# A change to a kernel

A Trainium2 kernel in Tile. Each change is traced through the code before it is run; then its result is given, and at the end why.

## The inputs

From the reference program:

~~~python
D_MODEL = 1024
BATCH = 1
SEQ = 512
DEPTH = 1
POOL_WINDOWS = (2, 4, 8, 16)
POOL_GROUPS = len(POOL_WINDOWS)
POOL_GROUP_W = 128
POOL_W = POOL_GROUPS * POOL_GROUP_W
N_HEADS = 8
HEAD_DIM = 64
N_KV_GROUPS = 2
HEADS_PER_GROUP = N_HEADS // N_KV_GROUPS
ATTN_W = N_HEADS * HEAD_DIM
KV_W = N_KV_GROUPS * HEAD_DIM
N_KV_SLOTS = 6
N_NSA_BRANCHES = 3
CMP_BLOCK = 32
CMP_STRIDE = 16
CMP_HIDDEN = 128
SEL_BLOCK = 64
N_SELECT = 16
WINDOW = 512
QUERY_CHUNK = 16
ROPE_THETA = 500000.0
ROT_DIM = HEAD_DIM // 4
N_MERGE = 2
D_FF = 2816
CONV_WIDTH = 3
IN_W = POOL_W + ATTN_W + N_KV_SLOTS * KV_W + N_HEADS * N_NSA_BRANCHES + N_MERGE * D_MODEL
RMS_EPS = 1e-6
NEG_INF = -1e30
SEL_FORCE = 1e9
kernel_name = "hybrid_pool_nsa_convffn"
_drawn_inputs = setup_inputs
def setup_inputs(seed: int = 0) -> dict:
    key = jax.random.key(seed)
    ks = jax.random.split(key, 20)
    f32 = jnp.float32
    def nrm(k, shape, s):
        return jax.random.normal(k, shape, f32) * s
    x = jax.random.normal(ks[0], (BATCH, SEQ, D_MODEL), f32)
    offsets = jax.random.randint(ks[1], (BATCH, 1), 0, 4096, dtype=jnp.int32)
    positions = (jnp.arange(SEQ, dtype=jnp.int32)[None, :] + offsets).astype(jnp.int32)
    return {
        "x": x,
        "positions": positions,
        "mix_norm_g": 1.0 + nrm(ks[2], (DEPTH, D_MODEL), 0.05),
        "w_in": nrm(ks[3], (DEPTH, D_MODEL, IN_W), D_MODEL ** -0.5),
        "q_norm_g": 1.0 + nrm(ks[4], (DEPTH, HEAD_DIM), 0.05),
        "k_norm_g": 1.0 + nrm(ks[5], (DEPTH, 3, HEAD_DIM), 0.05),
        "cmp_pe": nrm(ks[6], (DEPTH, 2, CMP_BLOCK, HEAD_DIM), 0.1),
        "cmp_w1": nrm(ks[7], (DEPTH, 2, CMP_BLOCK, HEAD_DIM, CMP_HIDDEN), (CMP_BLOCK * HEAD_DIM) ** -0.5),
        "cmp_w2": nrm(ks[8], (DEPTH, 2, CMP_HIDDEN, HEAD_DIM), CMP_HIDDEN ** -0.5),
        "pool_w": nrm(ks[9], (DEPTH, POOL_GROUPS, POOL_GROUP_W, POOL_GROUP_W), POOL_GROUP_W ** -0.5),
        "pool_scale": 1.0 + nrm(ks[10], (DEPTH, POOL_W), 0.1),
        "w_pool_out": nrm(ks[11], (DEPTH, POOL_W, D_MODEL), POOL_W ** -0.5),
        "w_nsa_out": nrm(ks[12], (DEPTH, ATTN_W, D_MODEL), ATTN_W ** -0.5),
        "w_out": nrm(ks[13], (DEPTH, D_MODEL, D_MODEL), D_MODEL ** -0.5),
        "ffn_norm_g": 1.0 + nrm(ks[14], (DEPTH, D_MODEL), 0.05),
        "w_up": nrm(ks[15], (DEPTH, D_MODEL, 2 * D_FF), D_MODEL ** -0.5),
        "conv_w": nrm(ks[16], (DEPTH, CONV_WIDTH, D_FF), CONV_WIDTH ** -0.5),
        "conv_b": nrm(ks[17], (DEPTH, D_FF), 0.01),
        "w_down": nrm(ks[18], (DEPTH, D_FF, D_MODEL), D_FF ** -0.5),
    }
def setup_inputs(seed=0):
    import zlib
    import numpy as np
    out = dict(_drawn_inputs(seed))
    spreads = {}
    factors = {'q_norm_g': 8.0, 'k_norm_g': 8.0, 'cmp_pe': 4.043, 'conv_b': 8.0}
    for name, (base, spread) in spreads.items():
        noise = np.random.default_rng([zlib.crc32(name.encode()), seed]).standard_normal(out[name].shape)
        drawn = base * np.exp(spread * noise) if base else spread * noise
        out[name] = jnp.asarray(drawn.astype(out[name].dtype))
    for name, factor in factors.items():
        out[name] = (out[name] * factor).astype(out[name].dtype)
    return out
~~~

## The kernel

This version passes the check below. Parts that the changes do not touch are left out, as marked.

~~~python
import math
from contextlib import ExitStack
import concourse.bass as bass
import concourse.tile as tile
from concourse import mybir
from concourse._compat import with_exitstack
F32 = mybir.dt.float32
F32R = mybir.dt.float32r
I32 = mybir.dt.int32
AF = mybir.ActivationFunctionType
ALU = mybir.AluOpType
AX = mybir.AxisListType.X
P = 128
T = 512
NT = 4
D = 1024
KD = 8
H = 8
DH = 64
NB = 31
FF = 2816
KF = 22
EPS = 1e-6
BIG = 1e30
INV = [1.0, 0.1939227432012558, 0.03760603070259094, 0.007292664609849453,
       0.0014142135623842478, 0.00027424818836152554, 5.3182957344688475e-05,
       1.0313385246263351e-05]
MAGIC = 12582912.0
TWO_PI_1 = 6.28125
TWO_PI_2 = 0.0019350051879882812
TWO_PI_3 = 3.019916e-07
PAR = {}
# ... lines 33 to 37 left out
NPAR = _o
CST = {}
# ... lines 40 to 43 left out
NCST = _o
@with_exitstack
def hybrid_layer(ctx: ExitStack, tc: tile.TileContext, xT, pos, par, cst, poolw, w1, wa, wb, wf,
                 wpo, wno, wout, wup, wdn, out):
    nc = tc.nc
    PE, ACT, DVE, POOL, SP = nc.tensor, nc.scalar, nc.vector, nc.gpsimd, nc.sync
    const = ctx.enter_context(tc.tile_pool(name="const", bufs=1))
    wpool = ctx.enter_context(tc.tile_pool(name="wpool", bufs=2))
    pages = ctx.enter_context(tc.tile_pool(name="pages", bufs=71))
    psmm = ctx.enter_context(tc.tile_pool(name="psmm", bufs=2, space=bass.MemoryType.PSUM,
                                          reuse_waits="tile"))
    ctx.enter_context(tc.manual_schedule())
    def page(name, shape=(P, T), dt=F32):
        return pages.tile(list(shape), dt, name=name, tag="pg")
    def f32(ap):
        return ap.bitcast(F32)
    chunks, place, loaded = [], {}, {}
    state = {"dma": 0, "split": 0}
    RAW = 3
    def add_chunk(key, ap, width, lo_engine="v"):
        place[key] = len(chunks)
        chunks.append((ap, width, lo_engine))
    def load_to(n):
        while state["dma"] < min(n, len(chunks)):
            i = state["dma"]
            ap, width, _ = chunks[i]
            raw = wpool.tile([P, 1120], F32, name="wraw", bufs=RAW)
            SP.dma_start(raw[:, :width], ap)
            loaded[i] = [raw]
            state["dma"] += 1
    def split_to(n):
        while state["split"] < min(n, len(chunks)):
            i = state["split"]
            load_to(i + 1)
            _, width, lo_engine = chunks[i]
            raw = loaded[i][0]
            hi = wpool.tile([P, 1120], F32R, name="whi")
            lo = wpool.tile([P, 1120], F32R, name="wlo")
            ACT.activation(hi[:, :width], raw[:, :width], AF.Copy)
            eng = DVE if lo_engine == "v" else POOL
            eng.tensor_sub(lo[:, :width], raw[:, :width], f32(hi[:, :width]))
            loaded[i] = [None, hi, lo]
            state["split"] += 1
    def weights(key):
        i = place[key]
        split_to(i + 2)
        load_to(i + 2 + RAW)
        return loaded[i][1], loaded[i][2]
    for k in range(KD):
        add_chunk(("a", k), wa[k], 768)
    for c in range(2):
        add_chunk(("b", c), wb[c].rearrange("p k n -> p (k n)"), 1120)
    NAMES = ["kc", "vc"] + [("u", i) for i in range(4)]
    for i, n in enumerate(NAMES):
        add_chunk(n, wf[i].rearrange("p k n -> p (k n)"), 1024)
    for f in range(8):
        add_chunk(("gp", f), wf[6 + f].rearrange("p k n -> p (k n)"), 1024, "p")
        if f % 2 == 0:
            add_chunk(("po", f // 2), wpo[f // 2].rearrange("p a k n -> p (a k n)"), 1024, "p")
    for f in range(8):
        add_chunk(("gn", f), wf[14 + f].rearrange("p k n -> p (k n)"), 1024, "p")
    for f in range(4):
        add_chunk(("no", f), wno[f].rearrange("p a k n -> p (a k n)"), 1024)
    for f in range(8):
        add_chunk(("out", f), wout[f].rearrange("p k n -> p (k n)"), 1024)
    for f in range(KF):
        add_chunk(("upg", f), wup[f, 0].rearrange("p k n -> p (k n)"), 1024)
        add_chunk(("upv", f), wup[f, 1].rearrange("p k n -> p (k n)"), 1024)
    for f in range(8):
        for c, (k0, k1) in enumerate(((0, 8), (8, 16), (16, 22))):
            add_chunk(("dn", f, c), wdn[f, :, k0:k1, :].rearrange("p k n -> p (k n)"), (k1 - k0) * P)
    def mm3_steps(ps, wh, wl, xh, xl, k0, k1, koff=0, nk=None):
        nk = k1 if nk is None else nk
        for k in range(k0, k1):
            a, b = wh[:, (k - koff) * P:(k - koff + 1) * P], wl[:, (k - koff) * P:(k - koff + 1) * P]
            PE.matmul(ps, a, xh[k], start=(k == 0), stop=False)
            PE.matmul(ps, a, xl[k], start=False, stop=False)
            PE.matmul(ps, b, xh[k], start=False, stop=(k == nk - 1))
            yield 3
    def mm3(*a, **kw):
        for _ in mm3_steps(*a, **kw):
            pass
    fill_queue, credit = [], [0.0]
    def fill(n):
        credit[0] += n
        while credit[0] > 0 and fill_queue:
            try:
                credit[0] -= next(fill_queue[0])
            except StopIteration:
                fill_queue.pop(0)
        if not fill_queue:
            credit[0] = 0.0
    def rsqrt(dst, v, tmp):
        s = [v.shape[0]] + list(v.shape[1:])
        y, a = dst, tmp
        DVE.tensor_copy(a, v.bitcast(I32))
        DVE.tensor_scalar(y.bitcast(I32), a, -0.5, 1597463007.0, op0=ALU.mult, op1=ALU.add)
        for _ in range(3):
            DVE.scalar_tensor_tensor(a, y, -0.5, y, op0=ALU.mult, op1=ALU.mult)
            DVE.tensor_mul(a, a, v)
            DVE.scalar_tensor_tensor(y, a, 1.5, y, op0=ALU.add, op1=ALU.mult)
    cs = const.tile([P, NCST], F32, name="cs")
    pr = const.tile([P, NPAR], F32, name="pr")
    ps_i = const.tile([P, 5], I32, name="ps_i")
    ACT.dma_start(pr, par)
    ACT.dma_start(cs, cst)
    ACT.dma_start(ps_i, pos)
    def C(n):
        return cs[:, CST[n][0]:CST[n][1]]
    def R(n):
        return pr[:, PAR[n][0]:PAR[n][1]]
    ident = C("ident")
    mask = C("mask").rearrange("p (a b) -> p a b", a=NT)
    cmask = C("cmask").rearrange("p (a b) -> p a b", a=NT)
    recip = C("recip").rearrange("p (a b) -> p a b", a=NT)
    ng = R("ng").rearrange("p (a b) -> p a b", a=4)
    convw = R("convw").rearrange("p (a b) -> p a b", a=KF)
    pe = R("pe").rearrange("p (a b) -> p a b", a=2)
    w2 = R("w2").rearrange("p (a b) -> p a b", a=2)
    ones = const.tile([P, P], F32, name="ones")
    POOL.memset(ones, 1.0)
    xr, xh, xl = [None] * KD, [None] * KD, [None] * KD
    acc = page("acc")
    def load_x(k):
        xr[k] = page("xr")
        SP.dma_start(xr[k], xT[k])
    load_x(0)
    load_to(1)
    load_x(1)
    load_to(2)
    lp = ctx.enter_context(tc.tile_pool(name="lp", bufs=1))
    early = ctx.enter_context(ExitStack())
    ep = early.enter_context(tc.tile_pool(name="early", bufs=1))
    pse = ctx.enter_context(ExitStack())
    psa = pse.enter_context(tc.tile_pool(name="psa", bufs=1, space=bass.MemoryType.PSUM,
                                         reuse_waits="tile"))
    psq = [psa.tile([P, 512], F32, name=f"psq{t}") for t in range(NT)]
    psk = [psa.tile([P, 2, 256], F32, name=f"psk{t}") for t in range(2)]
    posf = ep.tile([P, 5], F32, name="posf")
    DVE.tensor_copy(posf, ps_i)
    ang = ep.tile([P, 8, 5, 8], F32, name="ang")
    A, KQ, KH, KL = (ang[:, i] for i in range(4))
    inv = C("inv")
    DVE.tensor_mul(A, posf[:, :, None].to_broadcast([P, 5, 8]), inv[:, None, :].to_broadcast([P, 5, 8]))
    DVE.tensor_scalar(KQ, A, 1.0 / (2.0 * math.pi), MAGIC, op0=ALU.mult, op1=ALU.add)
    DVE.tensor_scalar_add(KQ, KQ, -MAGIC)
    DVE.tensor_scalar(KH, KQ, MAGIC * 4096.0, -MAGIC * 4096.0, op0=ALU.add, op1=ALU.add)
    DVE.tensor_sub(KL, KQ, KH)
    for c in (TWO_PI_1, TWO_PI_2, TWO_PI_3):
        for kk in (KH, KL):
            DVE.scalar_tensor_tensor(A, kk, -c, A, op0=ALU.mult, op1=ALU.add)
    lim = 3.1415925
    DVE.tensor_scalar(A, A, lim, -lim, op0=ALU.min, op1=ALU.max)
    rope = const.tile([P, 2, 5, 2, 8], F32, name="rope")
    ACT.activation(rope[:, 1, :, 1], A, AF.Sin)
    DVE.scalar_tensor_tensor(KQ, A, -1.0, A, op0=ALU.mult, op1=ALU.max)
    DVE.tensor_scalar(KQ, KQ, -1.0, math.pi / 2, op0=ALU.mult, op1=ALU.add)
    ACT.activation(rope[:, 0, :, 0], KQ, AF.Sin)
    DVE.tensor_copy(rope[:, 0, :, 1], rope[:, 0, :, 0])
    DVE.tensor_scalar_mul(rope[:, 1, :, 0], rope[:, 1, :, 1], -1.0)
    gq = ep.tile([P, DH], F32, name="gq")
    DVE.tensor_scalar_mul(gq, ng[:, 0], -0.125)
    mixg = R("mixg")
    for k in range(KD):
        if k >= 1 and k + 1 < KD:
            load_x(k + 1)
        xh[k] = page("xh", dt=F32R)
        xl[k] = page("xl", dt=F32R)
        ACT.activation(xh[k], xr[k], AF.Copy, scale=mixg[:, k:k + 1])
        DVE.scalar_tensor_tensor(xl[k], xr[k], mixg[:, k:k + 1], f32(xh[k]), op0=ALU.mult,
                                 op1=ALU.subtract)
        split_to(k + 1)
        load_to(k + 3)
        if k == 0:
            ACT.activation(acc, xr[k], AF.Square)
        else:
            sq = page("sq")
            ACT.activation(sq, xr[k], AF.Square)
            POOL.tensor_add(acc, acc, sq)
        _, wh, wl = loaded[place["a", k]]
        for a, b, s, e in ((xh, wh, k == 0, False), (xl, wh, False, False), (xh, wl, False, k == KD - 1)):
            for t in range(NT):
                st = a[k][:, t * P:(t + 1) * P]
                PE.matmul(psq[t], st, b[:, 0:512], start=s, stop=e)
                PE.matmul(psk[t // 2][:, t % 2], st, b[:, 512:768], start=s and t % 2 == 0, stop=e,
                          skip_group_check=True)
    weights(("b", 0))
    small = ep.tile([P, 6, 48], F32, name="small")
    rstd = const.tile([P, NT], F32, name="rstd")
    def norm_rstd(acc_tile, dst, pool):
        pt = pool.tile([P, 512], F32, name="mm")
        for t in range(NT):
            PE.matmul(pt[:, t:t + 1], acc_tile[:, t * P:(t + 1) * P], ones[:, 0:1], start=True, stop=True)
        v = const.tile([P, 2, NT], F32, name="nrv")
        DVE.tensor_scalar(v[:, 0], pt[:, 0:NT], 1.0 / D, EPS, op0=ALU.mult, op1=ALU.add)
        rsqrt(dst, v[:, 0], v[:, 1])
    def bcast_rstd(col, dst, pool):
        dg = page("diag", (P, NT, P))
        for t in range(NT):
            DVE.tensor_scalar_mul(dg[:, t], ident, col[:, t:t + 1])
        pt = pool.tile([P, 512], F32, name="mm")
        for t in range(NT):
            PE.matmul(pt[:, t * P:(t + 1) * P], ones, dg[:, t], start=True, stop=True)
        ACT.activation(dst, pt, AF.Copy)
    norm_rstd(acc, rstd, psmm)
    rhalf = const.tile([P, NT], F32, name="rhalf")
    DVE.tensor_scalar_mul(rhalf, rstd, 0.5)
    rb = const.tile([P, T], F32, name="rb")
    qk, ss = [None] * NT, small[:, 0].rearrange("p (t h) -> p t h", t=NT)
    def qk_out(t):
        x = ep.tile([P, 12, DH], F32, name=f"qk{t}")
        qk[t] = x
        xf = x.rearrange("p h d -> p (h d)")
        ACT.activation(xf[:, 0:512], psq[t], AF.Copy, scale=rstd[:, t:t + 1])
        ACT.activation(xf[:, 512:768], psk[t // 2][:, t % 2], AF.Copy, scale=rstd[:, t:t + 1])
        s = ep.tile([P, 12, DH], F32, name="sqk")
        ACT.activation(s, x, AF.Square)
        DVE.tensor_reduce(ss[:, t], s, axis=AX, op=ALU.add)
    vv, gates = [None] * NT, const.tile([P, NT, 24], F32, name="gates")
    pb = {}
    def proj_b(t):
        pt = psmm.tile([P, 512], F32, name="mm")
        pb[t] = pt
        for k in range(KD):
            wh, wl = (w[:, (k % 4) * 280:(k % 4 + 1) * 280] for w in loaded[place["b", k // 4]][1:])
            tk = slice(t * P, (t + 1) * P)
            PE.matmul(pt[:, :280], xh[k][:, tk], wh, start=(k == 0), stop=False)
            PE.matmul(pt[:, :280], xh[k][:, tk], wl, start=False, stop=False)
            PE.matmul(pt[:, :280], xl[k][:, tk], wh, start=False, stop=(k == KD - 1))
    def proj_b_out(t):
        pt = pb[t]
        v = page("vv", (P, 4, 2, DH), F32R)
        pv = pt[:, 0:256].rearrange("p (a d) -> p a d", a=4)
        ACT.activation(v[:, :, 0], pv, AF.Copy, scale=rstd[:, t:t + 1])
        DVE.scalar_tensor_tensor(v[:, :, 1], pv, rstd[:, t:t + 1], f32(v[:, :, 0]), op0=ALU.mult,
                                 op1=ALU.subtract)
        ACT.activation(gates[:, t], pt[:, 256:280], AF.Tanh, scale=rhalf[:, t:t + 1])
        vv[t] = v
    def rope_on(x, tmp, idx, n):
        np_ = x.shape[0]
        ct = rope[:np_, 0, idx].rearrange("p a b -> p (a b)")
        for o, i in ((0, 1), (1, 0)):
            DVE.tensor_mul(tmp[:, :, o * 8:(o + 1) * 8], x[:, :, i * 8:(i + 1) * 8],
                           rope[:np_, 1, idx, o][:, None, :].to_broadcast([np_, n, 8]))
        DVE.tensor_mul(x[:, :, 0:16], x[:, :, 0:16], ct[:, None, :].to_broadcast([np_, n, 16]))
        DVE.tensor_add(x[:, :, 0:16], x[:, :, 0:16], tmp)
    var, rs, tmp48 = small[:, 1], small[:, 2], small[:, 3]
    rs_t = rs.rearrange("p (t h) -> p t h", t=NT)
    QT = {}
    KT = {}
    split_q = {}
    def qk_norm(t):
        x = qk[t]
        DVE.tensor_mul(x, x, rs_t[:, t][:, :, None].to_broadcast([P, 12, DH]))
        POOL.tensor_mul(x[:, 8:12].rearrange("p (b g) d -> p b g d", b=2),
                        x[:, 8:12].rearrange("p (b g) d -> p b g d", b=2),
                        ng[:, 2:4][:, :, None, :].to_broadcast([P, 2, 2, DH]))
        DVE.tensor_mul(x[:, 0:8], x[:, 0:8], gq[:, None, :].to_broadcast([P, 8, DH]))
        tmp = ep.tile([P, 12, 16], F32, name="rt", bufs=2)
        rope_on(x, tmp, t, 12)
        qs = [page("qs", (P, 4, 2, DH), F32R) for _ in range(2)]
        ks = [page("ks", (P, 4, 2, DH), F32R) for _ in range(2)]
        for g in range(2):
            xg = x[:, 4 * g:4 * g + 4]
            ACT.activation(qs[g][:, :, 0], xg, AF.Copy)
            DVE.tensor_sub(qs[g][:, :, 1], xg, f32(qs[g][:, :, 0]))
        kx = x[:, 8:12][:, :, None, :].to_broadcast([P, 4, 2, DH])
        ACT.activation(ks[0], kx, AF.Copy)
        DVE.tensor_sub(ks[1], kx, f32(ks[0]))
        split_q[t] = (qs, ks)
    def qk_transpose(t):
        qs, ks = split_q[t]
        for g in range(2):
            pt = psl.tile([P, 4, P], F32, name="tr")
            for i in range(4):
                PE.transpose(pt[:, i], f32(qs[g][:, i].rearrange("p a d -> p (a d)")), ident)
            QT[g, t] = page("qt", (P, 4, P), F32R)
            ACT.activation(QT[g, t], pt, AF.Copy)
        for s in range(2):
            pt = psl.tile([P, 2, 2, P], F32, name="tr")
            for g in range(2):
                for b in range(2):
                    PE.transpose(pt[:, g, b], f32(ks[s][:, 2 * b + g].rearrange("p a d -> p (a d)")), ident)
            KT[s, t] = page("kt", (P, 2, 2, P), F32R)
            ACT.activation(KT[s, t], pt, AF.Copy)
    w1t = []
    for i in range(2):
        w = [page("w1") for _ in range(4)]
        for j in range(4):
            SP.dma_start(w[j].rearrange("p (a b) -> p a b", a=4), w1[i, :, 4 * j:4 * j + 4])
        w1t.append(w)
    pw = page("pw", (P, 4, P))
    SP.dma_start(pw, poolw)
    def feature_tile(key):
        wh, wl = weights(key)
        pt = psmm.tile([P, 512], F32, name="mm")
        yield from mm3_steps(pt, wh, wl, xh, xl, 0, KD)
        return pt
    KC = {}
    def cmp_in(i, key):
        pt = yield from feature_tile(key)
        kc = page("kc", (P, 2, 256))
        for g in range(2):
            for par_ in range(2):
                DVE.tensor_mul(kc[par_ * 64:(par_ + 1) * 64, g],
                               pt[g * 64:(g + 1) * 64, par_::2], rb[g * 64:(g + 1) * 64, par_::2])
        KC[i] = kc
    UB = [page("ypl%d" % i, dt=F32R) for i in range(8)]
# ... lines 352 to 354 left out
    def pool_in(gi):
        w = 2 << gi
        pt = yield from feature_tile(("u", gi))
        u = page("u")
        DVE.tensor_mul(u, pt, rb)
        src = u
        for lvl in range(gi + 1):
            sh = 1 << lvl
            dst = page("ps")
            POOL.tensor_copy(dst[:, 0:sh], src[:, 0:sh])
            POOL.tensor_add(dst[:, sh:], src[:, sh:], src[:, :T - sh])
            src = dst
        m = page("pm")
        DVE.scalar_tensor_tensor(m[:, w:], src[:, w:], 1.0 / w, u[:, w:], op0=ALU.mult, op1=ALU.subtract)
        DVE.tensor_mul(m[:, 0:w], src[:, 0:w], recip[:, gi, 0:w])
        DVE.tensor_sub(m[:, 0:w], m[:, 0:w], u[:, 0:w])
        hi, lo = page("pmh", dt=F32R), page("pml", dt=F32R)
        ACT.activation(hi, m, AF.Copy)
        DVE.tensor_sub(lo, m, f32(hi))
        pooled[gi] = (hi, lo)
    pscale = R("pscale")
    def pool_mix(gi):
        if gi == 0:
            ACT.activation(pwh, pw, AF.Copy)
            DVE.tensor_sub(pwl, pw, f32(pwh))
        hi, lo = pooled[gi]
        pt = psmm.tile([P, 512], F32, name="mm")
        PE.matmul(pt, pwh[:, gi], hi, start=True, stop=False)
        PE.matmul(pt, pwh[:, gi], lo, start=False, stop=False)
        PE.matmul(pt, pwl[:, gi], hi, start=False, stop=True)
        ACT.activation(yph[gi], pt, AF.Copy, scale=pscale[:, gi:gi + 1])
        DVE.scalar_tensor_tensor(ypl[gi], pt, pscale[:, gi:gi + 1], f32(yph[gi]), op0=ALU.mult,
                                 op1=ALU.subtract)
        yield 3
    gpy, thn = [None] * 8, [None] * 8
    def gate_tile(key):
        pt = yield from feature_tile(key)
        t = page("th")
        DVE.tensor_mul(t, pt, rb)
        ACT.activation(t, t, AF.Tanh, scale=0.5)
        return t
    def pool_gate(f):
        gpy[f] = yield from gate_tile(("gp", f))
    def pool_out(f):
        wh, wl = weights(("po", f // 2))
        o = (f % 2) * 512
        pt = psmm.tile([P, 512], F32, name="mm")
        yield from mm3_steps(pt, wh[:, o:o + 512], wl[:, o:o + 512], yph, ypl, 0, 4)
        DVE.scalar_tensor_tensor(gpy[f], gpy[f], 1.0, pt, op0=ALU.add, op1=ALU.mult)
    def nsa_gate(f):
        thn[f] = yield from gate_tile(("gn", f))
    proj_b(0)
    bcast_rstd(rstd, rb, psmm)
    qk_out(0)
    qk_out(1)
    proj_b_out(0)
    proj_b(1)
    qk_out(2)
    qk_out(3)
    pse.close()
    psl = ctx.enter_context(ExitStack())
    late_ps = psl
    psl = late_ps.enter_context(tc.tile_pool(name="psl", bufs=2, space=bass.MemoryType.PSUM,
                                             reuse_waits="tile"))
    DVE.tensor_scalar(var, small[:, 0], 1.0 / DH, EPS, op0=ALU.mult, op1=ALU.add)
    rsqrt(rs, var, tmp48)
    proj_b_out(1)
    qk_norm(0)
    proj_b(2)
    proj_b_out(2)
    proj_b(3)
    proj_b_out(3)
    DVE.tensor_scalar(gates, gates, 1.0, 0.5, op0=ALU.add, op1=ALU.mult)
    kcT = lp.tile([P, 2, 64], F32R, name="kcT")
    vst = lp.tile([96, 2, DH], F32R, name="vst")
    chid, kcs = {}, []
    def compress(i):
        pt = psl.tile([P, 512], F32, name="tr")
        for l in range(16):
            PE.matmul(pt[:, 128:129], w1t[i][l // 4][:, (l % 4) * P:(l % 4 + 1) * P], pe[:, i, l:l + 1],
                      start=(l == 0), stop=(l == 15))
        for l in range(16):
            PE.matmul(pt[:, 0:62], w1t[i][l // 4][:, (l % 4) * P:(l % 4 + 1) * P],
                      KC[i][:, :, l:l + 8 * (NB - 1) + 1:8],
                      start=(l == 0), stop=(l == 15))
        b = lp.tile([P, 2], F32, name="cb", bufs=2)
        DVE.tensor_copy(b[:, 0:1], pt[:, 128:129])
        DVE.tensor_scalar_mul(b[:, 1:2], pt[:, 128:129], 0.5)
        ph = pt[:, 0:62].rearrange("p (g n) -> p g n", g=2)
        hid = lp.tile([P, 2, 32], F32, name="hid", bufs=2)
        th = lp.tile([P, 2, NB], F32, name="hth", bufs=2)
        z = lp.tile([P, 2, NB], F32, name="hz", bufs=2)
        DVE.memset(hid, 0.0)
        ACT.activation(th, ph, AF.Tanh, bias=b[:, 1:2], scale=0.5)
        DVE.tensor_scalar_add(z, ph, b[:, 0:1])
        DVE.scalar_tensor_tensor(hid[:, :, 0:NB], th, 1.0, z, op0=ALU.add, op1=ALU.mult)
        chid[i] = hid
    def compress_out(i):
        pk = psl.tile([P, 512], F32, name="tr")
        PE.matmul(pk[0:64, 0:64], chid[i].rearrange("p g n -> p (g n)"), w2[:, i], start=True, stop=True)
        return pk
    def compress_k():
        pk = compress_out(0)
        x = lp.tile([64, 1, DH], F32, name="kcx")
        DVE.tensor_scalar_mul(x[:, 0], pk[0:64, 0:64], 0.5)
        sq = lp.tile([64, DH], F32, name="kcs")
        sm = lp.tile([64, 4], F32, name="kcm")
        DVE.tensor_mul(sq, x[:, 0], x[:, 0])
        DVE.tensor_reduce(sm[:, 0:1], sq, axis=AX, op=ALU.add)
        DVE.tensor_scalar(sm[:, 1:2], sm[:, 0:1], 1.0 / DH, EPS, op0=ALU.mult, op1=ALU.add)
        rsqrt(sm[:, 2:3], sm[:, 1:2], sm[:, 3:4])
        DVE.scalar_tensor_tensor(x[:, 0], x[:, 0], sm[:, 2:3], ng[0:64, 1], op0=ALU.mult, op1=ALU.mult)
        tmp = lp.tile([64, 1, 16], F32, name="kct")
        rope_on(x, tmp, 4, 1)
        ks = lp.tile([64, 2, 2, DH], F32R, name="kcsp")
        kx = x.to_broadcast([64, 2, DH])
        ACT.activation(ks[:, 0], kx, AF.Copy)
        DVE.tensor_sub(ks[:, 1], kx, f32(ks[:, 0]))
        kcs.append(ks)
    def compress_kt():
        ks = kcs[0]
        pt = psl.tile([P, 512], F32, name="tr")
        for s in range(2):
            PE.transpose(pt[:, s * 64:(s + 1) * 64], f32(ks[:, s].rearrange("p a d -> p (a d)")),
                         ident[0:64, 0:64])
        ACT.activation(kcT, pt[:, 0:128].rearrange("p (a b) -> p a b", a=2), AF.Copy)
    def compress_v():
        pk = compress_out(1)
        for g in range(2):
            src = pk[g * 32:(g + 1) * 32, 0:64]
            for s in range(2):
                ACT.activation(vst[s * 32:(s + 1) * 32, g], src, AF.Copy, scale=0.5)
            DVE.scalar_tensor_tensor(vst[64:96, g], src, 0.5, f32(vst[g * 32:(g + 1) * 32, g]),
                                     op0=ALU.mult, op1=ALU.subtract)
# ... lines 489 to 491 left out
    def cmp_scores(i):
        pt = psl.tile([P, 8, 32], F32, name="tr", padded_shape=[P, 16, 32])
        for h in range(H):
            g, hh = divmod(h, 4)
            for s in range(2):
                PE.matmul(pt[:, h], QT[g, i][:, hh], kcT[:, s, g * 32:(g + 1) * 32], start=(s == 0),
                          stop=(s == 1))
        e = page("ce", (P, 8, 32))
        sm = lp.tile([P, 3, 8], F32, name="csm", bufs=2)
        DVE.tensor_add(e, pt, cmask[:, i][:, None, :].to_broadcast([P, 8, 32]))
        DVE.tensor_reduce(sm[:, 0], e, axis=AX, op=ALU.min)
        DVE.tensor_sub(e, e, sm[:, 0][:, :, None].to_broadcast([P, 8, 32]))
        ACT.activation(e, e, AF.Exp, scale=-1.0)
        DVE.tensor_reduce(sm[:, 1], e, axis=AX, op=ALU.add)
        DVE.reciprocal(sm[:, 2], sm[:, 1])
        DVE.scalar_tensor_tensor(sm[:, 2], sm[:, 2], valid[:, i:i + 1], gates[:, i, 0::3],
                                 op0=ALU.mult, op1=ALU.mult)
        DVE.tensor_mul(e, e, sm[:, 2][:, :, None].to_broadcast([P, 8, 32]))
        st = late.tile([P, 8, 3, 32], F32R, name="cst")
        ACT.activation(st[:, :, 0], e, AF.Copy)
        ACT.activation(st[:, :, 2], e, AF.Copy)
        DVE.tensor_sub(st[:, :, 1], e, f32(st[:, :, 0]))
        cps[i] = st
    def cmp_transpose(i):
        for g in range(2):
            pt = psl.tile([P, 4, P], F32, name="tr")
            for hh in range(4):
                PE.transpose(pt[0:96, hh], f32(cps[i][:, 4 * g + hh].rearrange("p a n -> p (a n)")), ident)
            ACT.activation(PTc[g][:, :, i * P:(i + 1) * P], pt[0:96], AF.Copy)
# ... lines 521 to 523 left out
    def scores(h, i):
        g, hh = divmod(h, 4)
        n = i + 1
        ps = psl.tile([P, 4, 2, P], F32, name="sc", bufs=1)
        for j in range(n):
            for s in range(2):
                PE.matmul(ps[:, j], QT[g, i][:, hh], KT[s, j][:, g], start=(s == 0 and j % 2 == 0),
                          stop=(s == 1), skip_group_check=True)
        sm = lp.tile([P, 4, 2], F32, name="asm", bufs=4)
        if n > 2:
            pp = [page("pp")[:, :n * P].rearrange("p (j k) -> p j k", k=P) for _ in range(2)]
        else:
            x = page("pp").rearrange("p (b j k) -> p b j k", b=2, k=P)
            pp = [x[:, b, :n] for b in range(2)]
        for b in range(2):
            DVE.tensor_tensor_reduce(out=pp[b], in0=ps[:, 0:n, b], in1=mask[:, NT - n:NT], scale=1.0,
                                     scalar=3.0e38, op0=ALU.add, op1=ALU.min, accum_out=sm[:, 0, b:b + 1])
        for b in range(2):
            ACT.activation(pp[b], pp[b], AF.Exp, bias=sm[:, 0, b:b + 1], scale=-1.0,
                           accum_out=sm[:, 1, b:b + 1])
        DVE.reciprocal(sm[:, 2], sm[:, 1])
        DVE.tensor_mul(sm[:, 3], sm[:, 2], gates[:, i, 3 * h + 1:3 * h + 3])
        for b in range(2):
            DVE.tensor_scalar_mul(pp[b], pp[b], sm[:, 3, b:b + 1])
            Pt[h, b, i] = pp[b]
    BLOCKS = (((0, 0), (0, 1), (0, 2), (0, 3)), ((1, 1), (1, 2), (1, 3)),
              (None, (3, 3), (2, 2), (2, 3)))
    def transposes(h, b, r):
# ... lines 552 to 555 left out
        pt = psl.tile([P, 512], F32, name="tr")
# ... lines 557 to 561 left out
        DVE.tensor_sub(lo[:, s], pt[:, s], f32(hi[:, s]))
        a = PT.setdefault((h, b), ([None] * 3, [None] * 3))
        a[0][r], a[1][r] = hi, lo
    def av(h, b):
        g = h // 4
        hi, lo = PT[h, b]
        if b == 0:
            po[h] = psl.tile([P, 512], F32, name="av", bufs=2)
        o = po[h]
        parts = [(0, 0, 0, 0), (1, 0, 1, 128), (2, 256, 2, 256), (2, 0, 3, 256)]
        if b == 1:
            PE.matmul(o[0:64], vst[:, g], PTc[g][:, h % 4], start=False, stop=False)
            parts = parts[::-1]
        for r, s, j, t0 in parts:
            n = 512 - t0
            v = vv[j][:, 2 * b + g]
            def low():
                PE.matmul(o[0:64, t0:], v[:, 0], lo[r][:, s:s + n], start=False, stop=False)
            if b == 1:
                low()
            PE.matmul(o[:, t0:], v.rearrange("p a d -> p (a d)"), hi[r][:, s:s + n],
                      start=(b == 0 and j == 0), stop=(b == 1 and j == 0))
            if b == 0:
                low()
    def av_out(h):
        o = po[h]
        c = h % 2
        tmp = page("ot")
        if c == 0:
            Oraw[h // 2] = page("oraw")
        x = Oraw[h // 2]
        ACT.activation(tmp[0:64], o[64:128], AF.Copy)
        DVE.tensor_add(x[c * 64:(c + 1) * 64], o[0:64], tmp[0:64])
        if c == 1:
            ACT.activation(Oh[h // 2], x, AF.Copy)
            DVE.tensor_sub(Ol[h // 2], x, f32(Oh[h // 2]))
    fill_queue += [cmp_in(0, "kc"), cmp_in(1, "vc")] + [pool_in(gi) for gi in range(4)]
    fill_queue += [pool_mix(gi) for gi in range(4)]
    for f in range(8):
        fill_queue += [pool_gate(f), pool_out(f)]
    fill_queue += [nsa_gate(f) for f in range(8)]
    fill(24)
    qk_transpose(0)
    qk_norm(1)
    fill(24.5)
    qk_transpose(1)
    compress(0)
    qk_norm(2)
    fill(12)
    compress(1)
    compress_k()
    fill(12)
    qk_transpose(2)
    compress_v()
    qk_norm(3)
    early.close()
    late_sb = ctx.enter_context(ExitStack())
    late = late_sb.enter_context(tc.tile_pool(name="late", bufs=1, reuse_waits="tile"))
    PTc += [late.tile([96, 4, T], F32R, name=f"ptc{g}") for g in range(2)]
    fill(12)
    compress_kt()
    fill(12)
    qk_transpose(3)
    cmp_scores(0)
    scores(0, 0)
    fill(9)
    cmp_scores(1)
    scores(0, 1)
    fill(9)
    cmp_transpose(0)
    cmp_scores(2)
    scores(0, 2)
    fill(9)
    cmp_transpose(1)
    cmp_scores(3)
    scores(0, 3)
    fill(9)
    cmp_transpose(2)
    fill(6)
    cmp_transpose(3)
    fill(3)
    GAP = 5.2
    for h in range(H):
        def nxt(i):
            if h + 1 < H:
                scores(h + 1, i)
        for step in (lambda: nxt(3), lambda: transposes(h, 0, 0), lambda: transposes(h, 0, 1), lambda: nxt(2),
                     lambda: transposes(h, 0, 2), lambda: transposes(h, 1, 0), lambda: nxt(1),
                     lambda: av(h, 0), lambda: transposes(h, 1, 1), lambda: transposes(h, 1, 2),
                     lambda: nxt(0), lambda: av(h, 1), lambda: av_out(h)):
            step()
            fill(GAP)
    while fill_queue:
        fill(24)
    late_sb.close()
    late_ps.close()
    psz = ctx.enter_context(tc.tile_pool(name="psz", bufs=6, space=bass.MemoryType.PSUM,
                                         reuse_waits="tile"))
    turn = [0]
    def bank():
        turn[0] += 1
        pool = psmm if turn[0] % 4 == 0 else psz
        return pool.tile([P, 512], F32, name="mm")
    mh, ml = [], []
    for f in range(8):
        wh, wl = weights(("no", f // 2))
        o = (f % 2) * 512
        pt = bank()
        mm3(pt, wh[:, o:o + 512], wl[:, o:o + 512], Oh, Ol, 0, 4)
        m = thn[f]
        DVE.scalar_tensor_tensor(m, m, 1.0, pt, op0=ALU.add, op1=ALU.mult)
        DVE.tensor_add(m, m, gpy[f])
        hi, lo = page("mh", dt=F32R), page("ml", dt=F32R)
        ACT.activation(hi, m, AF.Copy, scale=0.5)
        DVE.scalar_tensor_tensor(lo, m, 0.5, f32(hi), op0=ALU.mult, op1=ALU.subtract)
        mh.append(hi)
        ml.append(lo)
    x2, gh, gl = [], [], []
    acc = page("acc")
    ffng = R("ffng")
    for f in range(8):
        xres = page("xres")
        SP.dma_start(xres, xT[f])
        wh, wl = weights(("out", f))
        pt = bank()
# ... lines 687 to 691 left out
        ACT.activation(hi, x, AF.Copy, scale=ffng[:, f:f + 1])
# ... lines 693 to 701 left out
    rstd2 = const.tile([P, NT], F32, name="rstd2")
    rb2 = const.tile([P, T], F32, name="rb2")
    convb = R("convb")
    yh, yl = [], []
    def up_pair(f, after=(None, None)):
        pts = []
        for s, key in enumerate(("upg", "upv")):
# ... lines 709 to 714 left out
        pg, pv = pts
        g, t = page("fg"), page("ft")
        DVE.tensor_mul(g, pg, rb2)
        ACT.activation(t, g, AF.Identity, scale=convw[:, f, 2:3], bias=convb[:, f:f + 1])
# ... lines 719 to 737 left out
        pt = bank()
# ... lines 739 to 744 left out
_INS = ["xT", "pos", "par", "cst", "poolw", "w1", "wa", "wb", "wf", "wpo", "wno", "wout", "wup", "wdn"]
def _layout(x, positions, mix_norm_g, w_in, q_norm_g, k_norm_g, cmp_pe, cmp_w1, cmp_w2, pool_w,
# ... lines 747 to 750 left out
    A = {}
# ... lines 752 to 758 left out
    def cols(a, n):
        return f(a)[0].reshape(n, P).T
    def stack2(a):
        return a.reshape(16, 2, DH, -1).transpose(1, 2, 0, 3).reshape(P, 16, -1)
# ... lines 763 to 773 left out
    q, kk = np.arange(P)[:, None], np.arange(P)[None, :]
# ... lines 775 to 782 left out
    cst = {
        "ident": np.eye(P), "mask": mask.reshape(P, -1), "cmask": cmask.reshape(P, -1),
        "valid": (t >= 31).astype(np.float32), "recip": np.broadcast_to(recip.reshape(-1), (P, 64)),
        "inv": np.broadcast_to(np.array(INV, np.float32), (P, 8)),
    }
# ... lines 788 to 795 left out
    def tiles(w):
        k, m = w.shape
        return w.reshape(k // P, P, m // P, P).transpose(2, 1, 0, 3)
    A["wf"] = np.concatenate([tiles(kv[:, 0]), tiles(kv[:, 1]), tiles(w_in[:, :512]),
                              tiles(w_in[:, 1816:])])
# ... lines 801 to 806 left out
def kernel(**inputs):
# ... lines 808 to 814 left out
    args = [nc.dram_tensor(n, a.shape, _mybir.dt.from_np(a.dtype), kind="ExternalInput").ap()
            for n, a in arrays.items()]
    args.append(nc.dram_tensor("out", (KD, P, T), F32, kind="ExternalOutput").ap())
# ... lines 818 to 823 left out
~~~

## The check

Each version is built for the chip and then run in the instruction-level simulator with its race detector on. The run must end, and the outputs must be finite and agree with the reference within bounds. A version can fail by a data race, a semaphore race, a deadlock, NaN or inf, wrong values, a read of memory that it has not written, or a refusal by the build. The simulator fills memory that was never written with NaN and refuses most reads of bytes that still belong to an earlier tile. Tile gives a tile its slot at its first write; tiles of one tag take their slots in the order in which the code first writes them, while other ready work may be reordered; a deadlock over slots is found when the kernel is built.

## Change 1, to the kernel above

~~~diff
--- before.py
+++ after.py
@@ -95,7 +95,7 @@
         add_chunk(("b", c), wb[c].rearrange("p k n -> p (k n)"), 1120)
     NAMES = ["kc", "vc"] + [("u", i) for i in range(4)]
     for i, n in enumerate(NAMES):
-        add_chunk(n, wf[i].rearrange("p k n -> p (k n)"), 1024)
+        add_chunk(n, wf[i].rearrange("p k n -> p (k n)"), 1024, "p")
     for f in range(8):
         add_chunk(("gp", f), wf[6 + f].rearrange("p k n -> p (k n)"), 1024, "p")
         if f % 2 == 0:
@@ -170,7 +170,6 @@
     load_x(0)
     load_to(1)
     load_x(1)
-    load_to(2)
     lp = ctx.enter_context(tc.tile_pool(name="lp", bufs=1))
     early = ctx.enter_context(ExitStack())
     ep = early.enter_context(tc.tile_pool(name="early", bufs=1))
@@ -179,55 +178,31 @@
                                          reuse_waits="tile"))
     psq = [psa.tile([P, 512], F32, name=f"psq{t}") for t in range(NT)]
     psk = [psa.tile([P, 2, 256], F32, name=f"psk{t}") for t in range(2)]
-    posf = ep.tile([P, 5], F32, name="posf")
-    DVE.tensor_copy(posf, ps_i)
-    ang = ep.tile([P, 8, 5, 8], F32, name="ang")
-    A, KQ, KH, KL = (ang[:, i] for i in range(4))
-    inv = C("inv")
-    DVE.tensor_mul(A, posf[:, :, None].to_broadcast([P, 5, 8]), inv[:, None, :].to_broadcast([P, 5, 8]))
-    DVE.tensor_scalar(KQ, A, 1.0 / (2.0 * math.pi), MAGIC, op0=ALU.mult, op1=ALU.add)
-    DVE.tensor_scalar_add(KQ, KQ, -MAGIC)
-    DVE.tensor_scalar(KH, KQ, MAGIC * 4096.0, -MAGIC * 4096.0, op0=ALU.add, op1=ALU.add)
-    DVE.tensor_sub(KL, KQ, KH)
-    for c in (TWO_PI_1, TWO_PI_2, TWO_PI_3):
-        for kk in (KH, KL):
-            DVE.scalar_tensor_tensor(A, kk, -c, A, op0=ALU.mult, op1=ALU.add)
-    lim = 3.1415925
-    DVE.tensor_scalar(A, A, lim, -lim, op0=ALU.min, op1=ALU.max)
     rope = const.tile([P, 2, 5, 2, 8], F32, name="rope")
-    ACT.activation(rope[:, 1, :, 1], A, AF.Sin)
-    DVE.scalar_tensor_tensor(KQ, A, -1.0, A, op0=ALU.mult, op1=ALU.max)
-    DVE.tensor_scalar(KQ, KQ, -1.0, math.pi / 2, op0=ALU.mult, op1=ALU.add)
-    ACT.activation(rope[:, 0, :, 0], KQ, AF.Sin)
-    DVE.tensor_copy(rope[:, 0, :, 1], rope[:, 0, :, 0])
-    DVE.tensor_scalar_mul(rope[:, 1, :, 0], rope[:, 1, :, 1], -1.0)
-    gq = ep.tile([P, DH], F32, name="gq")
-    DVE.tensor_scalar_mul(gq, ng[:, 0], -0.125)
-    mixg = R("mixg")
-    for k in range(KD):
-        if k >= 1 and k + 1 < KD:
-            load_x(k + 1)
-        xh[k] = page("xh", dt=F32R)
-        xl[k] = page("xl", dt=F32R)
-        ACT.activation(xh[k], xr[k], AF.Copy, scale=mixg[:, k:k + 1])
-        DVE.scalar_tensor_tensor(xl[k], xr[k], mixg[:, k:k + 1], f32(xh[k]), op0=ALU.mult,
-                                 op1=ALU.subtract)
-        split_to(k + 1)
-        load_to(k + 3)
-        if k == 0:
-            ACT.activation(acc, xr[k], AF.Square)
-        else:
-            sq = page("sq")
-            ACT.activation(sq, xr[k], AF.Square)
-            POOL.tensor_add(acc, acc, sq)
-        _, wh, wl = loaded[place["a", k]]
-        for a, b, s, e in ((xh, wh, k == 0, False), (xl, wh, False, False), (xh, wl, False, k == KD - 1)):
-            for t in range(NT):
-                st = a[k][:, t * P:(t + 1) * P]
-                PE.matmul(psq[t], st, b[:, 0:512], start=s, stop=e)
-                PE.matmul(psk[t // 2][:, t % 2], st, b[:, 512:768], start=s and t % 2 == 0, stop=e,
-                          skip_group_check=True)
-    weights(("b", 0))
+    gq = const.tile([P, DH], F32, name="gq")
+    def rope_tables():
+        posf = ep.tile([P, 5], F32, name="posf")
+        ang = ep.tile([P, 4, 5, 8], F32, name="ang")
+        A, KQ, KH, KL = (ang[:, i] for i in range(4))
+        inv = C("inv")
+        DVE.tensor_copy(posf, ps_i)
+        DVE.tensor_mul(A, posf[:, :, None].to_broadcast([P, 5, 8]), inv[:, None, :].to_broadcast([P, 5, 8]))
+        DVE.tensor_scalar(KQ, A, 1.0 / (2.0 * math.pi), MAGIC, op0=ALU.mult, op1=ALU.add)
+        DVE.tensor_scalar_add(KQ, KQ, -MAGIC)
+        DVE.tensor_scalar(KH, KQ, MAGIC * 4096.0, -MAGIC * 4096.0, op0=ALU.add, op1=ALU.add)
+        DVE.tensor_sub(KL, KQ, KH)
+        for c in (TWO_PI_1, TWO_PI_2, TWO_PI_3):
+            for kk in (KH, KL):
+                DVE.scalar_tensor_tensor(A, kk, -c, A, op0=ALU.mult, op1=ALU.add)
+        lim = 3.1415925
+        DVE.tensor_scalar(A, A, lim, -lim, op0=ALU.min, op1=ALU.max)
+        ACT.activation(rope[:, 1, :, 1], A, AF.Sin)
+        DVE.scalar_tensor_tensor(KQ, A, -1.0, A, op0=ALU.mult, op1=ALU.max)
+        DVE.tensor_scalar(KQ, KQ, -1.0, math.pi / 2, op0=ALU.mult, op1=ALU.add)
+        ACT.activation(rope[:, 0, :, 0], KQ, AF.Sin)
+        DVE.tensor_copy(rope[:, 0, :, 1], rope[:, 0, :, 0])
+        DVE.tensor_scalar_mul(rope[:, 1, :, 0], rope[:, 1, :, 1], -1.0)
+        DVE.tensor_scalar_mul(gq, ng[:, 0], -0.125)
     small = ep.tile([P, 6, 48], F32, name="small")
     rstd = const.tile([P, NT], F32, name="rstd")
     def norm_rstd(acc_tile, dst, pool):
@@ -245,40 +220,96 @@
         for t in range(NT):
             PE.matmul(pt[:, t * P:(t + 1) * P], ones, dg[:, t], start=True, stop=True)
         ACT.activation(dst, pt, AF.Copy)
-    norm_rstd(acc, rstd, psmm)
     rhalf = const.tile([P, NT], F32, name="rhalf")
-    DVE.tensor_scalar_mul(rhalf, rstd, 0.5)
     rb = const.tile([P, T], F32, name="rb")
+    mixg = R("mixg")
+    def split_x(k):
+        xh[k] = page("xh", dt=F32R)
+        xl[k] = page("xl", dt=F32R)
+        ACT.activation(xh[k], xr[k], AF.Copy, scale=mixg[:, k:k + 1])
+        DVE.scalar_tensor_tensor(xl[k], xr[k], mixg[:, k:k + 1], f32(xh[k]), op0=ALU.mult,
+                                 op1=ALU.subtract)
+    def square_x(k):
+        if k == 0:
+            ACT.activation(acc, xr[k], AF.Square)
+        else:
+            sq = page("sq")
+            ACT.activation(sq, xr[k], AF.Square)
+            POOL.tensor_add(acc, acc, sq)
+    def round_a(k):
+        _, wh, wl = loaded[place["a", k]]
+        for a, b, s, e in ((xh, wh, k == 0, False), (xl, wh, False, False), (xh, wl, False, k == KD - 1)):
+            for t in range(NT):
+                st = a[k][:, t * P:(t + 1) * P]
+                PE.matmul(psq[t], st, b[:, 0:512], start=s, stop=e)
+                PE.matmul(psk[t // 2][:, t % 2], st, b[:, 512:768], start=s and t % 2 == 0, stop=e,
+                          skip_group_check=True)
+    split_x(0)
+    split_to(1)
+    load_x(2)
+    load_to(2)
+    split_x(1)
+    for k in range(KD):
+        round_a(k)
+        split_to(k + 2)
+        for n in (2 * k + 2, 2 * k + 3):
+            if n < KD:
+                split_x(n)
+                if n + 1 < KD:
+                    load_x(n + 1)
+        load_to(k + 4)
+        for n in (2 * k, 2 * k + 1):
+            if n < KD:
+                square_x(n)
+        if k == 3:
+            rope_tables()
+        if k == 4:
+            norm_rstd(acc, rstd, psmm)
+            DVE.tensor_scalar_mul(rhalf, rstd, 0.5)
+        if k == 5:
+            bcast_rstd(rstd, rb, psmm)
+    split_to(place["b", 1] + 1)
+    load_to(place["b", 1] + 1 + RAW)
     qk, ss = [None] * NT, small[:, 0].rearrange("p (t h) -> p t h", t=NT)
-    def qk_out(t):
-        x = ep.tile([P, 12, DH], F32, name=f"qk{t}")
-        qk[t] = x
-        xf = x.rearrange("p h d -> p (h d)")
-        ACT.activation(xf[:, 0:512], psq[t], AF.Copy, scale=rstd[:, t:t + 1])
-        ACT.activation(xf[:, 512:768], psk[t // 2][:, t % 2], AF.Copy, scale=rstd[:, t:t + 1])
+    def qk_square(t):
         s = ep.tile([P, 12, DH], F32, name="sqk")
-        ACT.activation(s, x, AF.Square)
+        ACT.activation(s[:, 0:8].rearrange("p h d -> p (h d)"), psq[t], AF.Square, scale=rstd[:, t:t + 1])
+        ACT.activation(s[:, 8:12].rearrange("p h d -> p (h d)"), psk[t // 2][:, t % 2], AF.Square,
+                       scale=rstd[:, t:t + 1])
         DVE.tensor_reduce(ss[:, t], s, axis=AX, op=ALU.add)
     vv, gates = [None] * NT, const.tile([P, NT, 24], F32, name="gates")
     pb = {}
-    def proj_b(t):
+    def b_weights(k):
+        return (w[:, (k % 4) * 280:(k % 4 + 1) * 280] for w in loaded[place["b", k // 4]][1:])
+    def proj_v(r):
         pt = psmm.tile([P, 512], F32, name="mm")
-        pb[t] = pt
-        for k in range(KD):
-            wh, wl = (w[:, (k % 4) * 280:(k % 4 + 1) * 280] for w in loaded[place["b", k // 4]][1:])
-            tk = slice(t * P, (t + 1) * P)
-            PE.matmul(pt[:, :280], xh[k][:, tk], wh, start=(k == 0), stop=False)
-            PE.matmul(pt[:, :280], xh[k][:, tk], wl, start=False, stop=False)
-            PE.matmul(pt[:, :280], xl[k][:, tk], wh, start=False, stop=(k == KD - 1))
-    def proj_b_out(t):
-        pt = pb[t]
+        pb[r] = pt
+        for t in (2 * r, 2 * r + 1):
+            o, tk = pt[:, (t % 2) * 256:(t % 2 + 1) * 256], slice(t * P, (t + 1) * P)
+            for k in range(KD):
+                wh, wl = b_weights(k)
+                PE.matmul(o, xh[k][:, tk], wh[:, 0:256], start=(k == 0), stop=False)
+                PE.matmul(o, xh[k][:, tk], wl[:, 0:256], start=False, stop=False)
+                PE.matmul(o, xl[k][:, tk], wh[:, 0:256], start=False, stop=(k == KD - 1))
+    def v_out(t):
+        pv = pb[t // 2][:, (t % 2) * 256:(t % 2 + 1) * 256].rearrange("p (a d) -> p a d", a=4)
         v = page("vv", (P, 4, 2, DH), F32R)
-        pv = pt[:, 0:256].rearrange("p (a d) -> p a d", a=4)
         ACT.activation(v[:, :, 0], pv, AF.Copy, scale=rstd[:, t:t + 1])
         DVE.scalar_tensor_tensor(v[:, :, 1], pv, rstd[:, t:t + 1], f32(v[:, :, 0]), op0=ALU.mult,
                                  op1=ALU.subtract)
-        ACT.activation(gates[:, t], pt[:, 256:280], AF.Tanh, scale=rhalf[:, t:t + 1])
         vv[t] = v
+    def proj_gates():
+        pt = psmm.tile([P, 512], F32, name="mm")
+        for t in range(NT):
+            o, tk = pt[:, t * 24:(t + 1) * 24], slice(t * P, (t + 1) * P)
+            for k in range(KD):
+                wh, wl = b_weights(k)
+                PE.matmul(o, xh[k][:, tk], wh[:, 256:280], start=(k == 0), stop=False)
+                PE.matmul(o, xh[k][:, tk], wl[:, 256:280], start=False, stop=False)
+                PE.matmul(o, xl[k][:, tk], wh[:, 256:280], start=False, stop=(k == KD - 1))
+        for t in range(NT):
+            ACT.activation(gates[:, t], pt[:, t * 24:(t + 1) * 24], AF.Tanh, scale=rhalf[:, t:t + 1])
+        DVE.tensor_scalar(gates, gates, 1.0, 0.5, op0=ALU.add, op1=ALU.mult)
     def rope_on(x, tmp, idx, n):
         np_ = x.shape[0]
         ct = rope[:np_, 0, idx].rearrange("p a b -> p (a b)")
@@ -292,13 +323,19 @@
     QT = {}
     KT = {}
     split_q = {}
-    def qk_norm(t):
-        x = qk[t]
-        DVE.tensor_mul(x, x, rs_t[:, t][:, :, None].to_broadcast([P, 12, DH]))
+    def qk_scale(t):
+        x = ep.tile([P, 12, DH], F32, name=f"qk{t}")
+        qk[t] = x
+        DVE.tensor_mul(x[:, 0:8], psq[t].rearrange("p (h d) -> p h d", d=DH),
+                       rs_t[:, t, 0:8][:, :, None].to_broadcast([P, 8, DH]))
+        DVE.tensor_mul(x[:, 8:12], psk[t // 2][:, t % 2].rearrange("p (h d) -> p h d", d=DH),
+                       rs_t[:, t, 8:12][:, :, None].to_broadcast([P, 4, DH]))
+        POOL.tensor_mul(x[:, 0:8], x[:, 0:8], gq[:, None, :].to_broadcast([P, 8, DH]))
         POOL.tensor_mul(x[:, 8:12].rearrange("p (b g) d -> p b g d", b=2),
                         x[:, 8:12].rearrange("p (b g) d -> p b g d", b=2),
                         ng[:, 2:4][:, :, None, :].to_broadcast([P, 2, 2, DH]))
-        DVE.tensor_mul(x[:, 0:8], x[:, 0:8], gq[:, None, :].to_broadcast([P, 8, DH]))
+    def qk_rope(t):
+        x = qk[t]
         tmp = ep.tile([P, 12, 16], F32, name="rt", bufs=2)
         rope_on(x, tmp, t, 12)
         qs = [page("qs", (P, 4, 2, DH), F32R) for _ in range(2)]
@@ -319,6 +356,7 @@
                 PE.transpose(pt[:, i], f32(qs[g][:, i].rearrange("p a d -> p (a d)")), ident)
             QT[g, t] = page("qt", (P, 4, P), F32R)
             ACT.activation(QT[g, t], pt, AF.Copy)
+            fill(3)
         for s in range(2):
             pt = psl.tile([P, 2, 2, P], F32, name="tr")
             for g in range(2):
@@ -326,6 +364,7 @@
                     PE.transpose(pt[:, g, b], f32(ks[s][:, 2 * b + g].rearrange("p a d -> p (a d)")), ident)
             KT[s, t] = page("kt", (P, 2, 2, P), F32R)
             ACT.activation(KT[s, t], pt, AF.Copy)
+            fill(3)
     w1t = []
     for i in range(2):
         w = [page("w1") for _ in range(4)]
@@ -403,28 +442,29 @@
         DVE.scalar_tensor_tensor(gpy[f], gpy[f], 1.0, pt, op0=ALU.add, op1=ALU.mult)
     def nsa_gate(f):
         thn[f] = yield from gate_tile(("gn", f))
-    proj_b(0)
-    bcast_rstd(rstd, rb, psmm)
-    qk_out(0)
-    qk_out(1)
-    proj_b_out(0)
-    proj_b(1)
-    qk_out(2)
-    qk_out(3)
+    proj_v(0)
+    qk_square(0)
+    qk_square(1)
+    qk_square(2)
+    qk_square(3)
+    DVE.tensor_scalar(var, small[:, 0], 1.0 / DH, EPS, op0=ALU.mult, op1=ALU.add)
+    rsqrt(rs, var, tmp48)
+    DVE.tensor_mul(rs_t, rs_t, rstd[:, :, None].to_broadcast([P, NT, 12]))
+    v_out(0)
+    v_out(1)
+    qk_scale(0)
+    qk_scale(1)
+    proj_v(1)
+    qk_rope(0)
+    v_out(2)
+    v_out(3)
+    proj_gates()
+    qk_scale(2)
+    qk_scale(3)
     pse.close()
-    psl = ctx.enter_context(ExitStack())
-    late_ps = psl
+    late_ps = ctx.enter_context(ExitStack())
     psl = late_ps.enter_context(tc.tile_pool(name="psl", bufs=2, space=bass.MemoryType.PSUM,
                                              reuse_waits="tile"))
-    DVE.tensor_scalar(var, small[:, 0], 1.0 / DH, EPS, op0=ALU.mult, op1=ALU.add)
-    rsqrt(rs, var, tmp48)
-    proj_b_out(1)
-    qk_norm(0)
-    proj_b(2)
-    proj_b_out(2)
-    proj_b(3)
-    proj_b_out(3)
-    DVE.tensor_scalar(gates, gates, 1.0, 0.5, op0=ALU.add, op1=ALU.mult)
     kcT = lp.tile([P, 2, 64], F32R, name="kcT")
     vst = lp.tile([96, 2, DH], F32R, name="vst")
     chid, kcs = {}, []
@@ -600,27 +640,27 @@
     for f in range(8):
         fill_queue += [pool_gate(f), pool_out(f)]
     fill_queue += [nsa_gate(f) for f in range(8)]
-    fill(24)
+    fill(18)
     qk_transpose(0)
-    qk_norm(1)
-    fill(24.5)
+    qk_rope(1)
+    fill(12)
     qk_transpose(1)
     compress(0)
-    qk_norm(2)
-    fill(12)
+    qk_rope(2)
+    fill(9)
     compress(1)
     compress_k()
-    fill(12)
+    fill(6)
     qk_transpose(2)
     compress_v()
-    qk_norm(3)
+    qk_rope(3)
     early.close()
     late_sb = ctx.enter_context(ExitStack())
     late = late_sb.enter_context(tc.tile_pool(name="late", bufs=1, reuse_waits="tile"))
     PTc += [late.tile([96, 4, T], F32R, name=f"ptc{g}") for g in range(2)]
-    fill(12)
+    fill(9)
     compress_kt()
-    fill(12)
+    fill(9)
     qk_transpose(3)
     cmp_scores(0)
     scores(0, 0)
~~~

### Trace

1. Hunks in order.
- `NAMES` chunks get `"p"`: the `wlo` subtraction of kc, vc and u0–u3 moves from DVE to POOL.
- `load_to(2)` goes; the chunk 1 load moves after `load_x(2)`.
- The rope table code becomes `rope_tables()`; `ang` shrinks from 8 to 4 planes; `gq` moves from `ep` to `const`.
- `split_x`, `square_x` and `round_a` replace the first loop; `norm_rstd` runs at k=4, `bcast_rstd` at k=5.
- `qk_out` becomes `qk_square` plus `qk_scale`, both reading `psq`/`psk`.
- `proj_b` becomes `proj_v` (two token tiles per bank) and `proj_gates` (four 24-column groups in one bank).
- `qk_norm` becomes `qk_rope`; `qk_transpose` gains four `fill(3)`.
- `late_ps` is opened directly; the top-level `fill` amounts change.

2. x tiles. Before the loop `xr[0..2]` are loaded and 0 and 1 split. k=0 splits 2, loads 3, splits 3, loads 4. k=1 splits 4, loads 5, splits 5, loads 6. k=2 splits 6, loads 7, splits 7. `round_a(7)` needs `xh[7]`, written at k=2. `square_x` reaches 7 at k=3, so `acc` is complete before `norm_rstd` at k=4. Closed.

3. Weight slots. `split_to(k + 2)` after `round_a(k)` writes chunk k+1 over chunk k-1, last read by `round_a(k-1)`. At k=7 it splits chunk 8 (b0); then `split_to(place["b", 1] + 1)` splits 9 over a7. `load_to(k + 4)` loads chunk k+3 over raw k, already split. The next split, chunk 10, comes with `weights("kc")`, after `proj_gates`. Closed.

4. `rope_tables` at k=3 writes `posf`, all four `ang` planes, both halves of `rope`, and `gq`. The first reader is `qk_scale(0)`/`qk_rope(0)`, after the loop. Closed by the call at `if k == 3`.

5. PSUM. `psq` and `psk` take six banks, `psmm` two. In `proj_v` the second group's `start` comes after the first group's last matmul; the PSUM page of the Trainium skill says `first_mm` clears bits, not data, so the finished half survives. `proj_gates` likewise runs its groups one after another. Slots of `mm`: norm, bcast, v0 (over norm), v1 (over bcast), gates (over v0, after `v_out(1)`), kc (over v1, after `v_out(3)`). Can ACT in `v_out(1)` meet DVE in `v_out(0)` in one bank? Tile serializes two engines in one bank of a tensor. Closed.

6. Values. `qk_square` squares `rstd * psq`, the former quantity. `rs_t` is then multiplied by `rstd`, so `psq * rs_t` equals the former product. GpSimd in `qk_scale` touches only `x`, `gq` and `ng`, all SBUF, so PSUM is not involved. Closed.

7. Space. In bytes, padded to 32: wpool 31360, pages 145408, `lp` 4576, printed `const` 11296 + 256 for `gq` = 11552. `early` is now 18720, `late` 2×8192+3072 = 19456. The peak is 212352 against about 208 KiB. It fits by only a few hundred on the printed tiles; left-out lines could add to it.

8. Is KC ready for `compress`? Steps cost 3. `fill(18)` gives kc steps 1–6; T0 gives 7, 8, then the end of kc with vc step 1, then 2. `fill(12)` gives vc up to 6; T1 gives 7, 8, then the end of vc and u0 steps 1 and 2. `KC[0]` and `KC[1]` exist before `compress(0)`. Closed.

9. The `fill` totals meet another place: `st = late.tile([P, 8, 3, 32], F32R, name="cst")` in a pool with `bufs=1`. `cmp_scores(i)` writes `st(i)` on ACT, while `st(i-1)` is still to be read by `cmp_transpose(i-1)`, which is written later. So ACT stops at `ACT.activation(st[:, :, 0], e, AF.Copy)` until PE has gone through `scores(0, i)`, a `fill(9)` and the transposes. Does anything PE does in that window need ACT work written after that copy?

10. Windows before the change. Credit before `cmp_scores(0)`: 24+24.5+12+12+12+12 = 96.5, then 105.5 after the first `fill(9)`. Windows: 105.5→114.5 (steps 37–39), →123.5 (40–42), →132.5 (43–45). Step 41 starts u3: its weights were split by u2's `weights` call, and its `mm` slot was u1's, read at step 33. PE needs nothing from the stopped ACT. `pool_mix(0)` is step 49, reached only beyond credit 144, after `cmp_transpose(3)`.

11. Windows after the change. Fills: 18 + 12 (T0) + 12 + 12 (T1) + 9 + 6 + 12 (T2) + 9 + 9 + 12 (T3) = 111; `fill(9)` after `scores(0, 0)` makes 120, steps 1–40. Window 1: 120→129, steps 41–43; u3 starts, harmless as in step 10. Window 2: 129→138, steps 44–46. Window 3, between `cmp_scores(3)` and `cmp_transpose(2)`: 138→147, steps 47, 48, and 3 credits remain. `pool_in(3)` ends and `pool_mix(0)` starts inside the window.

12. `pool_mix(0)` issues `ACT.activation(pwh, pw, AF.Copy)`, `DVE.tensor_sub(pwl, pw, f32(pwh))`, then `PE.matmul(pt, pwh[:, gi], hi, start=True, stop=False)`. On ACT the `pwh` copy stands behind the `st(3)` copy. `st(3)` needs the one `cst` slot, freed by the PE transposes of `cmp_transpose(2)`. Those stand on PE behind the `pool_mix(0)` matmul, which waits for `pwh`. The cycle: ACT st(3) → PE transposes of st(2) → PE pool_mix matmul → ACT pwh → ACT st(3).

13. Could the `pwh` copy overtake? It reads only `pw`, loaded long before, so an engine order free to move ready work could break the cycle. The kernel enters `tc.manual_schedule()` and interleaves its fills by hand, which points to the written order on each engine; the Trainium skill states ScalarE's queue is strict FIFO once instructions are issued. The lines creating `pwh` (352–354) are left out, but `pool_mix` prints its only visible writer, under `gi == 0`.

14. Weighing: the projection and norm restructuring closes. The space sum is tight but fits as printed. The fault met first would be the slot cycle over `cst`, expected in every written-order schedule and likely found at build. The remaining doubt is whether ready ACT work may pass a waiting one. Forecast: deadlock.

Verdict before the run: it deadlocks (chance of passing: 25 in 100).

### Result

The version deadlocked.

~~~text
DeadlockException: Deadlock detected!
Tile wraw_1648 (needed by I-1649, InstDMACopy from kernel.py::71) is waiting for a slot of tag 'wraw' (without tag= or offset=, a tile's tag is its name) of pool 'wpool' (bufs=3); all of that tag's slots are held by wraw_1139, wraw_1233, wraw_1401.
Tile cst_1522 (needed by I-1523, InstActivation from kernel.py::551) is waiting for a slot of tag 'cst' (without tag= or offset=, a tile's tag is its name) of pool 'late' (bufs=1); all of that tag's slots are held by cst_1452.
If the tiles on a line above must be live at the same time, raise bufs= for their tag or give some of them another tag.
  line 858, in kernel: with _tile.TileContext(nc) as tc:
~~~

## Why change 1 failed

Another version passed the same check. Against the failing version:

~~~diff
--- before.py
+++ after.py
@@ -662,24 +662,13 @@
     compress_kt()
     fill(9)
     qk_transpose(3)
-    cmp_scores(0)
-    scores(0, 0)
-    fill(9)
-    cmp_scores(1)
-    scores(0, 1)
-    fill(9)
-    cmp_transpose(0)
-    cmp_scores(2)
-    scores(0, 2)
-    fill(9)
-    cmp_transpose(1)
-    cmp_scores(3)
-    scores(0, 3)
-    fill(9)
-    cmp_transpose(2)
-    fill(6)
-    cmp_transpose(3)
-    fill(3)
+    for i in range(NT):
+        cmp_scores(i)
+        fill(3)
+        scores(0, i)
+        fill(9)
+        cmp_transpose(i)
+        fill(3)
     GAP = 5.2
     for h in range(H):
         def nxt(i):
~~~

The `cst` line of the message is the cause. Pool `late` has `bufs=1`, so `st(3)` (`cst_1522`, by the count below) waits until the PE transposes of `cmp_transpose(2)` have read `st(2)` (`cst_1452`). Counting one id per tile and instruction, the printed lines between those two allocations give 3+18+9+12+27 = 69, which is exactly the number of ids between 1452 and 1522.

`cmp_scores(3)` is written before `cmp_transpose(2)`, with `scores(0, 3)` and `fill(9)` between. The new fills, with four `fill(3)` in each `qk_transpose`, bring the credit to 138 before that `fill(9)`. It runs steps 47 and 48, then `pool_mix(0)`. That matmul needs `ACT.activation(pwh, pw, AF.Copy)`, which stands behind `st(3)` on ACT, and the transposes stand behind the matmul on PE: a cycle.

The `wraw` line follows from it. The split of an older chunk is queued behind the stopped ACT, so the next load (likely at `gp0`) finds its three slots held.

The passing kernel had the same `cmp_scores`/`cmp_transpose` order, but its credit stood at 132.5 after the third window, short of the 144 needed for `pool_mix(0)`.

The repair's loop writes `cmp_transpose(i)` before `cmp_scores(i + 1)`. This cures the cycle: `st(i + 1)` then waits only on earlier-written work. The one-slot rule comes from the message and the code.

On a chip. The build stops while the instructions are being ordered, so no program exists and nothing reaches a chip.

The trace in hindsight. Step 12 decided it, on the credits of step 11: 111 before `cmp_scores(0)`, 120 after the first `fill(9)`, windows ending at 129, 138 and 147, with `pool_mix(0)` as step 49. Step 10's passing credits (96.5, 105.5, 114.5, 123.5, 132.5) recount correctly.

The result settles step 13's doubt: ready ACT work did not pass the waiting copy. It also bears out step 14's "likely found at build".

Step 13 inferred the written order from `tc.manual_schedule()`, and the creation of `pwh` is in left-out lines. Step 7's constant total recounts to 11296 using widths inferred from how the constants are used, since `NCST` and `NPAR` are left out; it stays open to left-out tiles.

To carry over. When a change shifts the amounts of interleaved filler work under a hand-written schedule, recount which filler falls between a one-slot tile's next write and the previous tile's last read. Check whether that filler makes the reading engine wait on work queued behind the blocked write.
